# A change to a kernel

A Trainium2 kernel in raw Bass. Each change is traced through the code before it is run; then its result is given, and at the end why.

## The inputs

From the reference program:

~~~python
D_MODEL = 1024
BATCH = 1
SEQ = 256
DEPTH = 2
HEAD_DIM = 64
BRANCH_WIDTH = 512
N_BRANCH = 4
SSM_HEADS = 8
SSM_HEAD_DIM = 64
SSM_INNER = SSM_HEADS * SSM_HEAD_DIM
SSM_GROUPS = 2
SSM_STATE = 128
SSM_CONV = 4
SSM_CHUNK = 256
SSM_CONV_CH = SSM_INNER + 2 * SSM_GROUPS * SSM_STATE
FOX_HEADS = 8
MOBA_HEADS = 8
MOBA_BLOCK = 256
MOBA_TOPK = 3
MOBA_Q_BLOCK = 64
DSA_HEADS = 8
IDX_HEADS = 4
IDX_DIM = 64
DSA_TOPK = 256
Q_BLOCK = 128
ROPE_THETA = 10000.0
FFN_HIDDEN = -(-8 * D_MODEL // (3 * 256)) * 256
EPS = 1e-6
IN_SPLITS = (
    SSM_INNER, SSM_INNER, SSM_GROUPS * SSM_STATE, SSM_GROUPS * SSM_STATE, SSM_HEADS,
    FOX_HEADS * HEAD_DIM, FOX_HEADS * HEAD_DIM, FOX_HEADS * HEAD_DIM, FOX_HEADS,
    MOBA_HEADS * HEAD_DIM, MOBA_HEADS * HEAD_DIM, MOBA_HEADS * HEAD_DIM,
    DSA_HEADS * HEAD_DIM, DSA_HEADS * HEAD_DIM, DSA_HEADS * HEAD_DIM,
    IDX_HEADS * IDX_DIM, IDX_DIM, IDX_HEADS,
)
D_IN = sum(IN_SPLITS)
CTX_LEN = 256
GRID_W = 64
A_HEADS = 4
def setup_inputs(seed=0):
    out = dict(first_inputs(seed))
    for name, value in second_inputs(seed + 1).items():
        if name != "x":
            out[name + "_2"] = value
    return out
def setup_inputs(seed=0):
    import zlib
    import numpy as np
    out = dict(_drawn_inputs(seed))
    spreads = {}
    factors = {'b_gate': 4.639,
     'norm1_g_2': 3.804,
     'ln_v_g_2': 6.679,
     'ln_v_b_2': 8.0,
     'b_s_2': 8.0,
     'q_norm_g_2': 8.0,
     'k_norm_g_2': 8.0,
     'lam_q1_2': 3.173,
     'lam_k1_2': 197.168,
     'lam_q2_2': 6.094,
     'lam_k2_2': 189.168,
     'subln_g_2': 5.692,
     'conv_b_2': 8.0,
     'ln_c_g_2': 8.0,
     'ln_c_b_2': 37.693,
     'ffn_conv_b_2': 8.0,
     'norm2_g_2': 3.944}
    for name, (base, spread) in spreads.items():
        noise = np.random.default_rng([zlib.crc32(name.encode()), seed]).standard_normal(out[name].shape)
        drawn = base * np.exp(spread * noise) if base else spread * noise
        out[name] = jnp.asarray(drawn.astype(out[name].dtype))
    for name, factor in factors.items():
        out[name] = (out[name] * factor).astype(out[name].dtype)
    return out
~~~

## The kernel

This version passes the check below. Parts that the changes do not touch are left out, as marked.

~~~python
import math
from contextlib import ExitStack
import numpy as np
import concourse.bass as bass
from concourse import mybir
ALU = mybir.AluOpType
ACT = mybir.ActivationFunctionType
F32 = mybir.dt.float32
F32R = mybir.dt.float32r
AX_X = mybir.AxisListType.X
P = 128
D = 1024
KD = D // P
SEQ = 256
DEPTH = 2
EPS = 1e-6
NEG = -1e30
NW = 512
# ... lines 19 to 21 left out
C_Z, C_XBC, C_DT = 0, 512, 1536
# ... lines 23 to 34 left out
B_HEADS, B_V, B_QK = 4, 128, 64
C_Q, C_K, C_V, C_C = 512, 1024, 1536, 2048
IN_COLS = 2560
C_CONV = 31
PADC = C_CONV // 2
MODS = 6
RING_W, RING_S, AHEAD = 4, 4, 3
OPERAND_AT, OPERAND_STEP = 384, 512
SLAB_K = 2
# ... lines 44 to 46 left out
class Step:
    def __init__(self, kind, n=None, gain=None, x=None, sums0=None, out0=None, used=None, src=None, col=None,
                 waits=None, dst=None, kt=None, bank=None, hi=None, blocks=None, s=None, weight=None, layer=None, row=None,
                 w=None, act=None, tiles=None, banks=None, first=None, last=None, c=None, a=None, evac=None, turned=None,
# ... lines 51 to 57 stand in the diff
        self.w, self.act, self.tiles, self.banks, self.first, self.last, self.c, self.a, self.evac = w, act, tiles, banks, first, last, c, a, evac
        self.turned, self.ready, self.l, self.bank_t, self.xs, self.h, self.q, self.sums, self.ybanks = turned, ready, l, bank_t, xs, h, q, sums, ybanks
# ... lines 60 to 65 stand in the diff
        self.steps = []
        self.uses = [0] * 8
# ... lines 68 to 70 left out
        self.free = FREE_BANKS
        self.slabs = []
# ... lines 73 to 80 left out
    def misc(self):
        return self.bank(self.free[self.tick("free_turn") % len(self.free)])
# ... lines 83 to 90 left out
    def tick(self, name, n=1):
        self.count[name] = self.count.get(name, 0) + n
        return self.count[name]
    def now(self, name):
        return self.count.get(name, 0)
    def add(self, kind, **k):
        st = Step(kind=kind, **k)
        self.steps.append(st)
        return st
def warm(pl, n):
    return Step(kind="warm", n=n, waits=[("psum_free7", pl.uses[7])])
def drained(*banks):
    return [(f"psum_free{b}", k + 1) for b, k in banks]
# ... lines 104 to 111 left out
def weave(slabs, others):
    out, i = [], 0
    for at, st in others:
        while i < min(at, len(slabs)):
            out.append(slabs[i])
            i += 1
        out.append(st)
    return out + slabs[i:]
def riding(slabs, att, splits):
# ... lines 121 to 130 stand in the diff
            banks.append(pl.gemm_bank())
        for at, k in enumerate(order):
            n = min(SLAB_K, nk - k)
            last = at == len(order) - 1
            st = Step(kind="slab", s=len(pl.slabs), weight=weight, layer=layer, row=row0 + k, n=n, col=col0 + a, w=w,
                      act=act, kt=kt0 + k, tiles=tiles, banks=banks, first=at == 0, last=last, c=c, a=a, evac=evac,
                      turned=turned, **more)
            st.ready = []
            if c == 0 and hasdict:
# ... lines 140 to 151 stand in the diff
                    st.after = mod_ride(pl, pl.mod_bank)
                elif pl.mod_since % pl.mod_every == pl.mod_gap:
                    st.after = mod_reader(pl, pl.mod_bank)
            elif (pl.mod_queue or pl.mod_last) and tiles == 2 and st.s >= 3 * RING_W:
                if pl.mod_queue and at % 4 == 0 and at + 3 < len(order):
                    st.after = mod_ride(pl, pl.next_bank())
                elif at % 4 == 2:
                    st.after = mod_reader(pl, pl.next_bank())
    return steps
# ... lines 161 to 165 left out
    st = Step(kind="slab", s=len(pl.slabs), weight="w_mod_2", layer=l, c=c, evac="mod", mc=n, banks=[pl.bank(bank)],
              first=True, last=True, war=pl.mod_reads[n - 2] if n >= 2 else [])
    b, use = st.banks[0]
    st.used = (f"psum_full{b}", use + 1)
# ... lines 170 to 175 left out
    st = pl.mod_last.pop(0)
    l, c, part = st.layer, st.c, st.c // KD
    bk = pl.bank(bank)
    pl.mod_reads.append([(f"psum_full{bk[0]}", bk[1] + 1)])
    if part in (2, 5):
        return [Step(kind="mod_gate", l=l, c=c, mc=st.mc, gate=part // 3, j=c % KD, waits=drained(*st.banks), banks=[bk])]
    steps = [Step(kind="mod_cols", l=l, c=c, mc=st.mc, waits=drained(*st.banks), banks=[bk])]
    if part in (1, 4) and c % KD == KD - 1:
        steps.append(Step(kind="mod_gain", l=l, i=part // 3, waits=drained(bk)))
    return steps
def plan_first(pl):
    pl.mod_queue = [(i, c) for i in range(DEPTH) for c in MOD_COLS]
    for l in range(DEPTH):
        def split(src, col, waits, dst, kt, blocks=2):
# ... lines 190 to 194 left out
        def norm(g):
            n = pl.tick("norms")
            x0 = pl.now("x_new")
            if n > 1:
                pl.steps.append(warm(pl, 14))
            ss = [split("x", 256 * i, [("x_new", x0 - 2 + 2 * (i // 2))], "act", 2 * i) for i in range(4)]
            for st in ss:
                st.gain = g
            pl.steps += ss
            pl.add("norm", n=n, x=x0)
            return n, split_ready(ss)
# ... lines 206 to 212 left out
        nm, ready = norm(2 * l)
# ... lines 214 to 289 left out
        for st in moba:
# ... lines 291 to 298 left out
        first = len(pl.slabs)
# ... lines 300 to 303 left out
        for st in pl.slabs[first:]:
            st.pool = st.evac != "mod" and st.s % 3 == 0
        half = proj(3, 0, y[3])
# ... lines 307 to 311 left out
        nm, ready = norm(2 * l + 1)
        hidden, waiting, ups = [], [], {}
        pl.last_ffn, pl.x_ffn = len(pl.slabs), pl.now("x_new")
        for c, (a, w) in enumerate(widths(FFN)):
# ... lines 316 to 324 left out
            waiting = []
            for k in range(0, w, 2 * P):
                st = split("hb%d" % (f % 2), k, drained(*ups[c]), "hid", (a + k) // P, min(2, (w - k) // P))
                st.c = c
                waiting.append(st)
# ... lines 330 to 364 stand in the diff
        ct = Step(kind="cT", l=l, tiles=T, banks=[pl.misc(), pl.misc()])
        taps = [PADC] + [k for k in range(C_CONV) if k != PADC]
        wide = [Step(kind="c_taps", l=l, tiles=T, banks=ct.banks, n=taps[i:i + 4], last=i + 4 >= C_CONV)
# ... lines 368 to 370 left out
        for i, (g, tiles, at) in enumerate(((gq, T, 4), (gk, 4, 12))):
            more = dict(l=l, i=i, tiles=tiles, waits=landed(g), sq0=pl.now("qk_sq"))
# ... lines 373 to 376 left out
        gelu = Step(kind="gelu", l=l, tiles=T, waits=landed(ga))
        def ln(col, g, waits):
            n = pl.tick("lns")
# ... lines 380 to 388 stand in the diff
        units = [(t, h) for t in range(T) for h in range(B_HEADS)]
# ... lines 390 to 392 left out
        pl.turns = (0, 1)
# ... lines 394 to 421 left out
        pl.mod_queue = [(l, c) for c in MOD_GATES[0]]
        stream = mod_ride(pl, pl.gemm_turn()) + mod_ride(pl, pl.gemm_turn())
        for i in range(2, KD + 2):
# ... lines 425 to 430 left out
            if i == 4:
                cback = Step(kind="cback", l=l, tiles=T, banks=[pl.gemm_bank() for i in range(T // 2)])
                cln = ln(C_C, 2, drained(*cback.banks))
# ... lines 434 to 437 left out
        pl.turns = (0, 1, 2, 3)
        order = [0, 1, 6, 7, 2, 3, 4, 5]
        cols = [0, P] + [C_Q + P * i for i in range(4)] + [C_C, C_C + P]
        done = {0: drained(*agate.banks), 6: [("csilu_out", l + 1)], 2: [("subln_out", subs[-1].n)]}
# ... lines 442 to 450 stand in the diff
                    if summed:
# ... lines 452 to 465 stand in the diff
        pl.mod_every = 0
        pl.turns = (0, 1, 2, 3)
# ... lines 468 to 470 left out
SUB_EXP = 10
# ... lines 472 to 474 left out
def build(nc, A, out, second=True):
    pl = Planner()
# ... lines 477 to 479 left out
    pl.steps = [one for st in pl.steps for one in [st] + st.after]
    slabs, dense = pl.slabs, pl.dense
# ... lines 482 to 487 stand in the diff
        sems = {}
        def sem(name):
            if name not in sems:
                sems[name] = ctx.enter_context(nc.semaphore(name))
            return sems[name]
        def need(eng, waits):
            for name, value in waits:
                if value > 0:
                    eng.wait_ge(sem(name), value)
        def fill(eng, bank):
            need(eng, [(f"psum_free{bank[0]}", bank[1])])
        def filled(eng, bank):
            need(eng, [(f"psum_full{bank[0]}", bank[1] + 1)])
        def full(bank):
            return sem(f"psum_full{bank[0]}")
        def free(bank):
            return sem(f"psum_free{bank[0]}")
        wraw = sb("wraw", [P, RING_W, SLAB_K, NW])
        whi = sb("whi", [P, RING_S, SLAB_K, NW], F32R)
        wlo = sb("wlo", [P, RING_S, SLAB_K, NW], F32R)
# ... lines 508 to 511 left out
        sums = sb("sums", [P, 2])
# ... lines 513 to 517 left out
        stream = sb("stream", [P, 2])
# ... lines 519 to 524 stand in the diff
        modT = sb("modT", [P, DEPTH, MODS * KD, 2])
        modg = sb("modg", [P, DEPTH, 2, KD, 2])
# ... lines 527 to 531 left out
        psum = ctx.enter_context(nc.psum_tensor("psum", [P, 8, 512], F32))
# ... lines 533 to 553 left out
        bias = sb("bias", [P, 2, NW], F32, one)
# ... lines 555 to 585 left out
        def stationary(act, kt, t, lo):
            if act == "act":
                return (act_l if lo else act_h)[:, kt, t * P:(t + 1) * P]
            if act == "hid":
                return (hid_l if lo else hid_h)[:, kt, t * P:(t + 1) * P]
            if act == "act2":
                return (act2_l if lo else act2_h)[:, kt, t * P:(t + 1) * P]
            if act == "hid2":
                return (hid2_l if lo else hid2_h)[:, kt, t * P:(t + 1) * P]
            o = 4 if act == "y1" else 0
            return (y_l if lo else y_h)[:, o + kt, t * P:(t + 1) * P]
# ... lines 597 to 613 left out
        def bank3(bk, n=2):
            return psum[:, bk[0], 0:n * SEQ].rearrange("p (k n) -> p k n", k=n)
        one.close()
        two = ctx.enter_context(ExitStack())
        act2_h = sb("act2_h", [P, KD, 4 * P], F32R, two)
        act2_l = sb("act2_l", [P, KD, 4 * P], F32R, two)
        gates2 = sb("gates2", [P, 2, 2, D], F32, two)
        with ExitStack() as own:
            hid2_h = sb("hid2_h", [P, KF, 4 * P], F32R, own)
# ... lines 623 to 630 stand in the diff
        wsT = sb("wsT", [P, 4, P], F32, two)
# ... lines 632 to 637 left out
        held = sb("held", [P, 4 * 4], F32, two)
# ... lines 639 to 647 left out
        mt = cacc
# ... lines 649 to 666 left out
        def tap_views(st, b, k):
            n, d = st.tiles * P, k - PADC
# ... lines 669 to 674 stand in the diff
            eng.tensor_tensor(wlo[:, i, 0:st.n, 0:st.w], wraw[:, st.s % RING_W, 0:st.n, 0:st.w],
                              whi[:, i, 0:st.n, 0:st.w].bitcast(F32), ALU.subtract).then_inc(sem(st.split[0]), 1)
# ... lines 677 to 726 left out
                                     ).then_inc(sem("ctx_landed"), 16)
# ... lines 728 to 750 left out
            sp.wait_ge(sem("x_new"), pl.now("x_new"))
# ... lines 752 to 754 left out
        def _(pool):
            steps = taps_done = 0
            def done(ins):
                nonlocal steps
                steps += 1
                ins.then_inc(sem("pool_step"), 1)
                pool.wait_ge(sem("pool_step"), steps)
            def rstds(out, ssq, width, ready):
                done(pool.tensor_scalar(out, ssq, 1.0 / width, EPS, ALU.mult, ALU.add))
                pool.tensor_tensor(out, out, minus_half[:, 0:out.shape[1]], ALU.pow).then_inc(sem(ready), 1)
            pool.memset(condm[:, :, :], 0.0).then_inc(sem("cond_zero"), 1)
# ... lines 766 to 773 stand in the diff
                        m = scr[:, t, st.j * NW:(st.j + 1) * NW]
# ... lines 775 to 778 left out
                if st.kind == "postnorm":
                    pool.wait_ge(sem("post_sums"), 4 * (st.n + 1))
                    done(pool.tensor_tensor(psums[:, :, 0], psums[:, :, 0], psums[:, :, 1], ALU.add))
# ... lines 782 to 790 stand in the diff
                        v = ssq[:, t * 16 + st.i * 8:t * 16 + st.i * 8 + 8]
# ... lines 792 to 796 left out
                if st.kind == "c_taps_slow":
                    need(pool, drained(*st.banks))
# ... lines 799 to 837 left out
        def _(act):
            taps_done = 0
            def round_slab(s):
                if s >= len(slabs) or slabs[s].evac == "mod":
                    return
                st, d = slabs[s], slabs[s].d
                act.wait_ge(sem(f"slab_landed{s % RING_W}"), 16 * (s // RING_W + 1))
                if d >= RING_S:
# ... lines 846 to 851 stand in the diff
                if st.kind == "norm" and st.n == 1:
                    for s in range(1, AHEAD):
# ... lines 854 to 861 stand in the diff
                        act.wait_ge(sem("rstd_ready"), st.i)
                        filled(act, st.banks[0])
                        nc.scalar.activation(U[:, 0, st.a:st.a + st.w], psum[:, st.banks[0][0], 0:st.w],
                                             ACT.Copy, scale=rstd[:, 0:1]).then_inc(free(st.banks[0]), 1)
                    if st.evac == "gate":
                        for t in range(2):
                            need(act, drained(st.banks[t]))
# ... lines 869 to 887 left out
                    if st.evac == "p":
                        for t in range(st.tiles):
                            filled(act, st.banks[t])
                            nc.scalar.activation(p[:, t, st.col:st.col + st.w], psum[:, st.banks[t][0], 0:st.w],
                                                 ACT.Copy).then_inc(free(st.banks[t]), 1)
                    if st.evac == "ffg":
                        for j, bk in enumerate(st.banks):
                            need(act, drained(bk))
                            v = ft[:, j, 0:st.tiles * P]
                            nc.scalar.activation(v, v, ACT.Silu).then_inc(sem("ffn_silu"), 1)
                    if st.evac == "ffv":
                        for j, bk in enumerate(st.banks):
                            need(act, drained(bk))
# ... lines 901 to 928 stand in the diff
                    nc.scalar.activation(act2_h[:, st.k, 0:n], psum[:, st.bank[0], 0:n], ACT.Copy
                                         ).then_inc(sem("split2_hi"), 1)
                if st.kind == "qk_sums":
                    need(act, st.waits)
                    for t in range(st.tiles):
                        need(act, [("qk_ssq", st.sq0 + max(0, t - 1))])
                        a = C_Q + st.i * 512
                        nc.scalar.activation(sq[:, t % 2, 0:512], p[:, t, a:a + 512], ACT.Square).then_inc(sem("qk_sq"), 1)
# ... lines 937 to 1077 left out
        def _(dve):
# ... lines 1079 to 1083 left out
            def settle():
                dve.wait_ge(sem("dve_step"), steps)
# ... lines 1086 to 1091 stand in the diff
            split_slab(0)
            for st in pl.steps:
                if st.kind == "norm" and st.n == 1:
                    for s in range(1, AHEAD):
                        split_slab(s)
# ... lines 1097 to 1104 stand in the diff
                        dve.wait_ge(sem("rstd_ready"), st.i)
                        filled(dve, st.banks[1])
# ... lines 1107 to 1133 left out
                    if st.evac == "up":
                        need(dve, drained(*st.silu) + st.war)
                        for t in range(2):
                            filled(dve, st.banks[t])
                            dve.scalar_tensor_tensor(hb[:, st.f % 2, t, 0:st.w], psum[:, st.banks[t][0], 0:st.w],
# ... lines 1139 to 1152 stand in the diff
                            filled(dve, bk)
                            kb, n = st.col // P + j, st.tiles * P
# ... lines 1155 to 1187 left out
                if st.kind == "mod_gain":
                    need(dve, st.waits)
                    i = st.i
# ... lines 1191 to 1218 stand in the diff
                    dve.tensor_tensor(act2_l[:, st.k, 0:n], psum[:, st.bank[0], 0:n], act2_h[:, st.k, 0:n].bitcast(F32),
                                      ALU.subtract).then_inc(free(st.bank), 1)
# ... lines 1221 to 1377 left out
                                                     x[:, t, a:a + NW], ALU.mult, ALU.add).then_inc(sem("x_new"), 1)
# ... lines 1379 to 1564 left out
        def _(pe):
            def dot(out, lhsT, rhs, start=True, stop=True):
# ... lines 1567 to 1572 stand in the diff
                    pe.wait_ge(sem("consts_landed"), 16 * CONSTS)
                if st.kind == "slab" and st.evac == "mod":
# ... lines 1575 to 1579 left out
                    for k in range(KD):
# ... lines 1581 to 1621 stand in the diff
                        dot(psum[:, 7, 0:P], ident[:, :], ident[:, :])
                if st.kind == "mod_cols":
                    need(pe, st.waits)
                    fill(pe, st.banks[0])
                    dot(psum[:, st.banks[0][0], 0:2], modrow[:, st.mc % 2, :], stream[:, :]).then_inc(full(st.banks[0]), 1)
                if st.kind == "mod_gate":
# ... lines 1628 to 1633 left out
                    ins.then_inc(full(bk), 1)
# ... lines 1635 to 1642 stand in the diff
                    fill(pe, st.bank)
                    for t in range(st.tiles):
                        ins = turn(psum[:, st.bank[0], t * P:(t + 1) * P], p[:, t, st.col:st.col + P])
                    ins.then_inc(full(st.bank), 1)
# ... lines 1647 to 1826 left out
    rows = np.zeros((P, 2))
# ... lines 1828 to 1835 left out
    cols = np.concatenate([f["conv_w"], f["conv_b"][:, None]], 1)
# ... lines 1837 to 1868 left out
~~~

## The check

Each version is built for the chip and then run in the instruction-level simulator with its race detector on. The run must end, and the outputs must be finite and agree with the reference within bounds. A version can fail by a data race, a semaphore race, a deadlock, NaN or inf, wrong values, a read of memory that it has not written, or a refusal by the build. The simulator fills memory that was never written with NaN and refuses most reads of bytes that still belong to an earlier tile. The race detector takes semaphore waits and drains, with what follows from them, as order. Queue order serves between TensorE's matmuls and transposes, except in the row-tile case below; on another engine it does not order a compute instruction's write after an earlier compute instruction's read, whatever the distance. It also counts as data races, when nothing orders them, two engines on one PSUM bank and 32-partition quadrant, reads included; two matmuls from different row tiles of one tiling mode into one bank and quadrant; and two Pool instructions in which different Q7 cores both read or both write the same 16 partitions, the cores being counted from each operand's start partition. A wait on an engine's compute instruction covers its earlier compute instructions. Most reads of SBUF or PSUM bytes last written under another tensor's name are refused, padding included.

## Change 1, to the kernel above

~~~diff
--- before.py
+++ after.py
@@ -51,7 +51,7 @@
                  ready=None, l=None, bank_t=None, xs=None, h=None, q=None, sums=None, ybanks=None, heads=None, g=None, br=None,
                  j=None, vcol=None, qt=None, mix=None, x0=None, f=None, war=None, silu=None, mc=None, gate=None, i=None,
                  k=None, lo=None, halves=None, sq0=None, ssq0=None, t=None, k0=None, sq=None, n0=None, pool=False, split=None,
-                 d=None, after=()):
+                 d=None, parts=None, rest=None, after=()):
         self.kind = kind
         self.n, self.gain, self.x, self.sums0, self.out0, self.used, self.src, self.col, self.waits = n, gain, x, sums0, out0, used, src, col, waits
         self.dst, self.kt, self.bank, self.hi, self.blocks, self.s, self.weight, self.layer, self.row = dst, kt, bank, hi, blocks, s, weight, layer, row
@@ -60,6 +60,7 @@
         self.heads, self.g, self.br, self.j, self.vcol, self.qt, self.mix, self.x0, self.f = heads, g, br, j, vcol, qt, mix, x0, f
         self.war, self.silu, self.mc, self.gate, self.i, self.k, self.lo, self.halves, self.sq0 = war, silu, mc, gate, i, k, lo, halves, sq0
         self.ssq0, self.t, self.k0, self.sq, self.n0, self.pool, self.split, self.d = ssq0, t, k0, sq, n0, pool, split, d
+        self.parts, self.rest, self.rounds = parts, rest, []
         self.after = list(after)
 class Planner:
     def __init__(self):
@@ -121,10 +122,12 @@
     heads = [n for n, st in enumerate(att) if st.kind == "attn_v"]
     return (slabs[:1] + att[:1] + slabs[1:2] + interleave(slabs[2:-3], att[1:heads[-1]]) + slabs[-3:-2] + att[heads[-1]:]
             + slabs[-2:-1] + splits + slabs[-1:])
-def gemm(pl, weight, layer, act, tiles, nk, col0, width, evac, row0=0, kt0=0, ready=(), turned=False, order=None, **more):
+def gemm(pl, weight, layer, act, tiles, nk, col0, width, evac, row0=0, kt0=0, ready=(), turned=False, order=None, parts=None, early=0, late=0,
+         **more):
     steps = []
     order = order or range(0, nk, SLAB_K)
     hasdict = isinstance(ready, dict)
+    held = []
     for c, (a, w) in enumerate(widths(width)):
         banks = []
         for _ in range(w // P if turned else tiles):
@@ -140,12 +143,22 @@
                 st.ready = [w for i in range(n) for w in ready.get(k + i, [])]
             elif c == 0 and at == 0:
                 st.ready = list(ready)
+            if c == 0 and at < early or a + w == width and at >= len(order) - late:
+                st.parts = parts
+                held.append(Step(kind="slab_rest", rest=st))
+                if isinstance(ready, list) and c == 0:
+                    st.ready, held[-1].ready = ([w for i in range(n) for w in half.get(k + i, [])] for half in ready)
+            elif isinstance(ready, list) and c == 0 and early:
+                st.ready = [w for half in ready for i in range(n) for w in half.get(k + i, [])]
             b, use = banks[-1]
             st.used = (f"psum_full{b}", use + 1) if last else ("slab_used", pl.tick("slab_used"))
             pl.slabs.append(st)
             st.d = len(pl.dense)
             pl.dense.append(st)
             steps.append(st)
+            if held and (last or c == 0 and at == early - 1):
+                steps += held
+                held = []
             if pl.mod_every:
                 pl.mod_since += 1
                 if pl.mod_queue and pl.mod_since % pl.mod_every == 0:
@@ -330,35 +343,54 @@
             hidden += waiting
         out = gemm(pl, "w_ffn_out", l, "hid", 2, KF, 0, D, "mix", ready=split_ready(hidden))
         pl.steps += weave(out, [(3, st) for st in waiting])
+        pl.last_out = out
         postnorm(2 * l + 1, out)
 def plan_second(pl):
     assert not pl.mod_queue and not pl.mod_last
     pl.mod_bank, pl.mod_gap, pl.turns = 7, 2, (0, 1, 2, 3)
+    def ending(root, splits):
+        last = pl.steps.pop()
+        pl.steps += [root, last] + splits[:2] + [Step(kind="res_rest", rest=last.rest)]
+        return []
     for l in range(DEPTH):
         T = 4 if l == 0 else 2
         pl.x_start[l] = pl.now("x_new")
-        def norm(i, tiles, summed):
-            n = pl.tick("norms2")
-            if not summed:
-                pl.tick("norm2_sums", 2 * tiles)
-            pl.add("norm2", n=n, tiles=tiles, x=pl.now("x_new"), sums=pl.now("norm2_sums"), first=not summed)
-            out = pl.tick("xn_out", tiles)
-            pl.steps.append(warm(pl, 40 if l == i == 0 else 24))
-            ss = [Step(kind="modsplit", l=l, i=i, k=k, tiles=tiles, bank=pl.misc(), waits=[("xn_out", out)],
-                       hi=pl.tick("split2_hi"), lo=pl.tick("mod_lo"),
-                       halves=[("mod_half", pl.tick("mod_half"))] if tiles == 4 else []) for k in range(KD)]
-            return {st.k: [("mod_lo", st.lo)] for st in ss}, between(ss)
+        def norm(i, tiles, sums, first=False, each=False):
+            n = pl.tick("roots2")
+            root = Step(kind="norm2", n=n, tiles=tiles, x=pl.now("x_new"), sums=sums, first=first)
+            out = pl.tick("xn_out", len(tiles))
+            ss = [Step(kind="modsplit", l=l, i=i, k=k, tiles=tiles, bank=pl.misc(), waits=[("xn_out", out)], lo=pl.tick("mod_lo"),
+                       q=pl.tick("mod_half"), last=each or k == KD - 2) for k in range(0, KD, 2)]
+            return root, ss, {st.k + i: [("mod_lo", st.lo)] for st in ss for i in range(2)}
         def between(ss):
-            return [(0, st) for st in ss[:5]] + [(1, st) for st in ss[5:7]] + [(2, st) for st in ss[7:]]
-        ready, ss = norm(0, 4, l > 0)
+            return [(0, st) for st in ss[:4]] + [(1, st) for st in ss[4:6]] + [(2, st) for st in ss[6:]]
+        lat, ctx = [0, 1], [2, 3]
+        now = pl.now("norm2_sums")
+        if l == 0:
+            end = pl.steps.pop()
+            at = pl.steps.index(pl.last_out[10])
+            root, c, of_ctx = norm(0, ctx, pl.tick("norm2_sums", 4), each=True)
+            pl.steps[at:at] = [Step(kind="ctx_sums", n=now)]
+            at = pl.steps.index(pl.last_out[14])
+            pl.steps[at:at] = [root]
+            root, a, of_lat = norm(0, lat, pl.tick("norm2_sums", 4), first=True)
+            pl.steps += c[:2] + [end]
+            ss = [(1, c[2]), (1, c[3]), (2, root), (3, a[0]), (3, a[1]), (4, a[2]), (5, a[3])]
+            ready = [of_ctx, of_lat]
+        else:
+            root, a, ready = norm(0, lat, now - 2)
+            ss = ending(root, a)
+            root, b, of_ctx = norm(0, ctx, now)
+            ss += [(1, a[2]), (2, a[3]), (2, root), (4, b[0]), (4, b[1]), (5, b[2]), (6, b[3])]
         pl.first_slab[l] = len(pl.slabs)
-        def project(col, tiles, ready=()):
-            return gemm(pl, "w_in_2", l, "act2", tiles, KD, col, NW, "p", ready=ready)
+        def project(col, tiles, ready=(), **more):
+            return gemm(pl, "w_in_2", l, "act2", tiles, KD, col, NW, "p", ready=ready, **more)
         def landed(*products):
             return drained(*[b for g in products for b in g[-1].banks])
-        gq = project(C_Q, T, ready)
+        gq = project(C_Q, T, ready, parts=[ctx, lat], early=3 if l == 0 else 0)
         gc = project(C_C, T)
-        gk = project(C_K, 4)
+        gk = project(C_K, 4, of_ctx if l else ())
+        moved = len(gq) - KD // SLAB_K
         ga = project(0, T)
         gv = project(C_V, 4)
         cglu = Step(kind="cglu", l=l, tiles=T, waits=landed(gc))
@@ -380,9 +412,10 @@
             more = dict(l=l, tiles=T, col=col, g=g, n=n, sq=pl.tick("ln_sq", T), waits=waits)
             return Step(kind="ln", **more), Step(kind="ln_scale", **more)
         aln = ln(A_W, 0, [("gelu_out", l + 1)])
-        others = ss + [(8, cglu), (9, ct)] + list(zip((9, 10, 11, 12, 16, 17, 18, 19), wide))
+        others = [(8, cglu), (9, ct)] + list(zip((9, 10, 11, 12, 16, 17, 18, 19), wide))
         others += [(10 + n, st) for n, st in enumerate(slow)]
         others += qk + [(16, qkt), (16, gelu), (18, aln[0]), (19, aln[1])]
+        others = ss + [(at + moved, st) for at, st in others]
         others.sort(key=lambda v: v[0])
         pl.steps += weave(gq + gc + gk + ga + gv, others)
         att, subs, pending = [], [], []
@@ -442,9 +475,9 @@
         ss = [Step(kind="ysplit", l=l, k=k, col=cols[k], tiles=T, bank=pl.misc(), waits=done.get(k, []),
                    hi=pl.tick("split2_hi")) for k in order]
         def residual(weight, act, nk, g, ready, summed, others=(), order=None):
-            out = gemm(pl, weight, l, act, T, nk, 0, D, "res", ready=ready, g=g, order=order)
+            out = gemm(pl, weight, l, act, T, nk, 0, D, "res", ready=ready, g=g, order=order, parts=[lat, ctx],
+                       late=3 if T == 4 else 0)
             for st in out:
-                st.first = st.first
                 if st.last:
                     st.x0, st.sums, st.l = pl.now("x_new"), pl.now("norm2_sums"), summed
                     pl.tick("x_new", T)
@@ -452,14 +485,26 @@
                         pl.tick("norm2_sums", T)
             pl.steps += weave(out, others)
         residual("w_out_2", "act2", KD, 0, {st.k: drained(st.bank) for st in ss}, True, between(ss), order[::SLAB_K])
-        ready, ss = norm(1, T, True)
+        now = pl.now("norm2_sums")
+        if T == 4:
+            root, a, ready = norm(1, lat, now - 2)
+            ss = ending(root, a)
+            root, b, of_ctx = norm(1, ctx, now)
+            ready = [ready, of_ctx]
+            ss += [(1, a[2]), (2, a[3]), (2, root), (3, b[0]), (3, b[1]), (4, b[2]), (5, b[3])]
+        else:
+            hot = warm(pl, 24)
+            root, a, ready = norm(1, lat, now)
+            pl.steps += [root, hot]
+            ss = [(0, a[0]), (0, a[1]), (1, a[2]), (2, a[3])]
         pl.mod_queue, pl.mod_every, pl.mod_since = [(l, c) for c in MOD_GATES[1]], 5, 0
         base = pl.now("hid_lo")
         pl.turns, pl.gemm_banks = tuple(range(7)), 0
         for c, (a, w) in enumerate(widths(FFN)):
             n0 = pl.now("hid_lo")
             for weight, evac in (("w_gate_2", "ffg"), ("w_val_2", "ffv")):
-                pl.steps += weave(gemm(pl, weight, l, "act2", T, KD, a, w, evac, ready=ready, turned=True, n0=n0), ss)
+                pl.steps += weave(gemm(pl, weight, l, "act2", T, KD, a, w, evac, ready=ready, turned=True, n0=n0,
+                                       parts=[lat, ctx], early=3 if T == 4 and c == 0 and weight == "w_gate_2" else 0), ss)
                 ready = ss = ()
             pl.tick("hid_lo", w // P)
         assert not pl.mod_queue and not pl.mod_last
@@ -482,6 +527,16 @@
     for st in dense:
         name = "slab_split_pool" if st.pool else "slab_split"
         st.split = (name, pl.tick(name))
+    used, waiting = -1, []
+    for st in pl.steps:
+        if st.kind == "slab":
+            waiting.append(st.s + AHEAD)
+        if st.kind in ("slab", "slab_rest"):
+            while waiting and (waiting[0] >= len(slabs) or slabs[waiting[0]].evac == "mod" or slabs[waiting[0]].d - RING_S <= used):
+                st.rounds.append(waiting.pop(0))
+            of = st.rest or st
+            if of.evac != "mod" and (st.rest or not st.parts):
+                used = of.d
     with ExitStack() as ctx:
         def sb(name, shape, dt=F32, stack=ctx):
             return stack.enter_context(nc.sbuf_tensor(name, shape, dt))
@@ -519,6 +574,8 @@
         cond = sb("cond", [P, KD, 2])
         condm = sb("condm", [P, KD, 32])
         modrow = sb("modrow", [P, 2, P])
+        rstd4 = sb("rstd4", [P, 4])
+        diag = sb("diag", [P, 4, P])
         sums4 = sb("sums4", [P, 4, 2])
         junk = sb("junk", [P, NW], mybir.dt.bfloat16)
         cols2 = sb("cols2", [P, DEPTH, COLS2])
@@ -623,8 +680,6 @@
             hid2_l = sb("hid2_l", [P, KF, 4 * P], F32R, own)
             ft = sb("ft", [P, 4, 4 * P], F32, own)
         p = sb("p", [P, 4, IN_COLS], F32, two)
-        rstd4 = sb("rstd4", [P, 4], F32, two)
-        diag = sb("diag", [P, 4, P], F32, two)
         kT = sb("kT", [P, B_HEADS, 4 * P], F32, two)
         qT = sb("qT", [P, B_HEADS, 4 * P], F32, two)
         rows2 = sb("rows2", [P, ROWS2], F32, two)
@@ -669,6 +724,11 @@
             o, src = (c[:, b, 0:n].rearrange("p (s n) -> p s n", n=SEQ) for c in (cacc, cin))
             to, fr = slice(max(0, -d), SEQ - max(0, d)), slice(max(0, d), SEQ + min(0, d))
             return o[:, :, to], src[:, :, fr], ctap(st.l, b, k)
+        def turned_rows(st):
+            m = p[:, 3, 0:2 * NW] if st.l == st.i == 0 else mt[:, :, :].rearrange("p a n -> p (a n)")
+            m = m[:, (st.lo % 2) * NW:(st.lo % 2 + 1) * NW].rearrange("p (k n) -> p k n", k=2)
+            a = st.tiles[0] * P
+            return m, lambda rows: rows[:, st.k:st.k + 2, a:a + SEQ]
         def lower_halves(eng, st):
             eng.wait_ge(sem("slab_rounded"), st.d + 1)
             i = st.d % RING_S
@@ -766,8 +826,9 @@
             done(pool.memset(minus_half[:, :], -0.5))
             pool.wait_ge(sem("consts_landed"), 16 * CONSTS)
             for st in pl.steps:
-                if st.kind == "slab" and st.s + AHEAD < len(slabs) and slabs[st.s + AHEAD].pool:
-                    lower_halves(pool, slabs[st.s + AHEAD])
+                for s in st.rounds:
+                    if s < len(slabs) and slabs[s].pool:
+                        lower_halves(pool, slabs[s])
                 if st.kind == "slab" and st.evac == "proj" and st.last and st.br:
                     for t in range(2):
                         need(pool, drained(st.banks[t]))
@@ -782,9 +843,9 @@
                     rstds(prstd[:, :], psums[:, :, 0], D, "prstd_ready")
                 if st.kind == "norm2":
                     pool.wait_ge(sem("norm2_sums"), st.sums)
-                    n = st.tiles
-                    done(pool.tensor_tensor(rstd4[:, 0:n], sums4[:, 0:n, 0], sums4[:, 0:n, 1], ALU.add))
-                    rstds(rstd4[:, 0:n], rstd4[:, 0:n], D, "rstd2_ready")
+                    r = slice(st.tiles[0], st.tiles[-1] + 1)
+                    done(pool.tensor_tensor(rstd4[:, r], sums4[:, r, 0], sums4[:, r, 1], ALU.add))
+                    rstds(rstd4[:, r], rstd4[:, r], D, "rstd2_ready")
                 if st.kind == "qk_sums":
                     for t in range(st.tiles):
                         pool.wait_ge(sem("qk_ssq"), st.sq0 + t + 1)
@@ -846,6 +907,12 @@
                     need(act, [dense[d - RING_S].used])
                 nc.scalar.activation(whi[:, d % RING_S, 0:st.n, 0:st.w], wraw[:, s % RING_W, 0:st.n, 0:st.w],
                                      ACT.Copy).then_inc(sem("slab_rounded"), 1)
+            def residual_squares(st, tiles):
+                for t in tiles:
+                    act.wait_ge(sem("x_new"), st.x0 + t + 1)
+                    need(act, [("norm2_sums", st.sums + max(0, t - 1))])
+                    nc.scalar.activation(ft[:, 2 + t % 2, :], x[:, t, st.a:st.a + st.w], ACT.Square,
+                                         accum_out=sums4[:, t, st.c:st.c + 1]).then_inc(sem("norm2_sums"), 1)
             act.wait_ge(sem("start_landed"), 16 * 3)
             round_slab(0)
             for st in pl.steps:
@@ -854,8 +921,9 @@
                         round_slab(s)
                 if st is conv_first:
                     act.wait_ge(sem("params_landed"), 16 * PARAMS)
+                for s in st.rounds:
+                    round_slab(s)
                 if st.kind == "slab":
-                    round_slab(st.s + AHEAD)
                     if not st.last:
                         continue
                     if st.evac == "u":
@@ -901,28 +969,35 @@
                             nc.scalar.activation(hid2_h[:, st.col // P + j, 0:st.tiles * P], ft[:, j, 0:st.tiles * P],
                                                  ACT.Copy).then_inc(sem("hid_hi"), 1)
                     if st.evac == "res" and st.l:
-                        for t in range(st.tiles):
-                            act.wait_ge(sem("x_new"), st.x0 + t + 1)
-                            need(act, [("norm2_sums", st.sums + max(0, t - 1))])
-                            nc.scalar.activation(ft[:, 2 + t % 2, :], x[:, t, st.a:st.a + st.w], ACT.Square,
-                                                 accum_out=sums4[:, t, st.c:st.c + 1]).then_inc(sem("norm2_sums"), 1)
+                        residual_squares(st, st.parts[0] if st.parts else range(st.tiles))
+                if st.kind == "res_rest" and st.rest.l:
+                    residual_squares(st.rest, st.rest.parts[1])
                 if st.kind == "cond":
                     act.wait_ge(sem("cond_zero"), 1)
                     act.wait_ge(sem("params_landed"), 16 * PARAMS)
                     nc.scalar.activation(condm[:, :, 0:2], cond[:, :, :], ACT.Silu).then_inc(sem("cond_silu"), 1)
-                if st.kind == "norm2":
-                    if st.first:
-                        act.wait_ge(sem("ctx_landed"), 16)
-                        for i, (t, c) in enumerate(((2, 0), (2, 1), (3, 0), (3, 1), (0, 0), (1, 0), (0, 1), (1, 1))):
-                            need(act, [("x_new", st.x + i - 7)] if t < 2 else [])
-                            need(act, [("norm2_sums", i)])
-                            nc.scalar.activation(junk[:, :], x[:, t, c * NW:(c + 1) * NW], ACT.Square,
-                                                 accum_out=sums4[:, t, c:c + 1]).then_inc(sem("norm2_sums"), 1)
+                if st.kind == "ctx_sums":
+                    act.wait_ge(sem("ctx_landed"), 16)
+                    for i, (t, c) in enumerate(((2, 0), (2, 1), (3, 0), (3, 1))):
+                        need(act, [("norm2_sums", st.n + i)])
+                        nc.scalar.activation(junk[:, :], x[:, t, c * NW:(c + 1) * NW], ACT.Square,
+                                             accum_out=sums4[:, t, c:c + 1]).then_inc(sem("norm2_sums"), 1)
+                if st.kind == "norm2" and st.first:
+                    for i, (t, c) in enumerate(((0, 0), (1, 0), (0, 1), (1, 1))):
+                        need(act, [("x_new", st.x + i - 3), ("norm2_sums", st.sums + i - 4)])
+                        nc.scalar.activation(junk[:, :], x[:, t, c * NW:(c + 1) * NW], ACT.Square,
+                                             accum_out=sums4[:, t, c:c + 1]).then_inc(sem("norm2_sums"), 1)
                 if st.kind == "modsplit":
-                    need(act, st.halves + drained(st.bank))
-                    n = st.tiles * P
-                    nc.scalar.activation(act2_h[:, st.k, 0:n], mt[:, st.k % 2, 0:n], ACT.Copy
-                                         ).then_inc(sem("split2_hi"), 1)
+                    m, h = turned_rows(st)
+                    act.wait_ge(sem("mod_ready"), 2 * st.l + st.i + 1)
+                    act.wait_ge(sem("mod_half"), st.q)
+                    need(act, [("mod_lo", st.lo - 2)])
+                    i, k = st.tiles[0] // 2, st.k + 1
+                    nc.scalar.activation(m[:, 1, :], psum[:, st.bank[0], SEQ:2 * SEQ], ACT.Identity,
+                                         scale=modg[:, st.l, st.i, k, i:i + 1], bias=modT[:, st.l, 24 * st.i + k, i:i + 1]
+                                         ).then_inc(sem("mod_own"), 1)
+                    act.wait_ge(sem("mod_own"), st.q)
+                    nc.scalar.activation(h(act2_h), m, ACT.Copy).then_inc(free(st.bank), 1)
                 if st.kind == "ysplit":
                     filled(act, st.bank)
                     n = st.tiles * P
@@ -1086,6 +1161,21 @@
             def split_slab(s):
                 if s < len(slabs) and slabs[s].evac != "mod" and not slabs[s].pool:
                     lower_halves(dve, slabs[s])
+            def residual_sum(st, tiles):
+                for t in tiles:
+                    bk = st.banks[t]
+                    filled(dve, bk)
+                    need(dve, [("x_new", st.x0 + max(0, t - 1))])
+                    r, c = ft[:, t % 2, 0:st.w], slice(st.a, st.a + st.w)
+                    dve.tensor_tensor(r, psum[:, bk[0], 0:st.w], gates2[:, st.g, t // 2, c], ALU.mult
+                                      ).then_inc(free(bk), 1)
+                    need(dve, drained(bk))
+                    dve.tensor_tensor(x[:, t, c], x[:, t, c], r, ALU.add).then_inc(sem("x_new"), 1)
+            def lower_rows(st):
+                m, h = turned_rows(st)
+                need(dve, drained(st.bank))
+                dve.tensor_tensor(h(act2_l), m, h(act2_h).bitcast(F32), ALU.subtract).then_inc(sem("mod_lo"), 1)
+            held_rows = None
             step(dve.memset(work[:, :, :], 0.0))
             settle()
             dve.wait_ge(sem("start_landed"), 16 * 3)
@@ -1097,8 +1187,9 @@
                 if st is conv_first:
                     dve.wait_ge(sem("consts_landed"), 16 * CONSTS)
                     dve.wait_ge(sem("params_landed"), 16 * PARAMS)
+                for s in st.rounds:
+                    split_slab(s)
                 if st.kind == "slab":
-                    split_slab(st.s + AHEAD)
                     if not st.last:
                         continue
                     if st.evac == "u":
@@ -1139,14 +1230,7 @@
                                                      rstd[:, t:t + 1], gate[:, st.f % 2, t, 0:st.w], ALU.mult, ALU.mult
                                                      ).then_inc(free(st.banks[t]), 1)
                     if st.evac == "res":
-                        for t, bk in enumerate(st.banks):
-                            filled(dve, bk)
-                            need(dve, [("x_new", st.x0 + max(0, t - 1))])
-                            r, c = ft[:, t % 2, 0:st.w], slice(st.a, st.a + st.w)
-                            dve.tensor_tensor(r, psum[:, bk[0], 0:st.w], gates2[:, st.g, t // 2, c], ALU.mult
-                                              ).then_inc(free(bk), 1)
-                            need(dve, drained(bk))
-                            dve.tensor_tensor(x[:, t, c], x[:, t, c], r, ALU.add).then_inc(sem("x_new"), 1)
+                        residual_sum(st, st.parts[0] if st.parts else range(st.tiles))
                     if st.evac == "ffg":
                         need(dve, [("hid_lo", st.n0)])
                         for j, bk in enumerate(st.banks):
@@ -1191,28 +1275,28 @@
                     dve.scalar_tensor_tensor(modg[:, st.l, i], modT[:, st.l, 24 * i + KD:24 * i + 2 * KD, :], 1.0,
                                              ng(st.l)[:, i, :].unsqueeze(2).to_broadcast([P, KD, 2]), ALU.add, ALU.mult
                                              ).then_inc(sem("mod_ready"), 1)
+                if st.kind == "res_rest":
+                    residual_sum(st.rest, st.rest.parts[1])
                 if st.kind == "norm2":
-                    need(dve, [("x_new", st.x)])
                     dve.wait_ge(sem("ctx_landed"), 16)
                     dve.wait_ge(sem("rstd2_ready"), st.n)
-                    for t in range(st.tiles):
+                    for t in st.tiles:
                         dve.tensor_scalar(diag[:, t, :], ident[:, :], rstd4[:, t:t + 1], None, ALU.mult
                                           ).then_inc(sem("xn_out"), 1)
                 if st.kind == "modsplit":
+                    m, h = turned_rows(st)
+                    i = st.tiles[0] // 2
                     dve.wait_ge(sem("mod_ready"), 2 * st.l + st.i + 1)
                     filled(dve, st.bank)
                     need(dve, [("mod_lo", st.lo - 2)])
-                    for i in range(st.tiles // 2):
-                        ins = dve.tensor_scalar(mt[:, st.k % 2, i * SEQ:(i + 1) * SEQ],
-                                                psum[:, st.bank[0], i * SEQ:(i + 1) * SEQ],
-                                                modg[:, st.l, st.i, st.k, i:i + 1],
-                                                modT[:, st.l, 24 * st.i + st.k, i:i + 1], ALU.mult, ALU.add)
-                        ins.then_inc(free(st.bank) if i == st.tiles // 2 - 1 else sem("mod_half"), 1)
-                    n = st.tiles * P
-                    for k in [st.k - 1] * (st.k > 0) + [st.k] * (st.k == KD - 1):
-                        dve.wait_ge(sem("split2_hi"), st.hi + k - st.k)
-                        dve.tensor_tensor(act2_l[:, k, 0:n], mt[:, k % 2, 0:n], act2_h[:, k, 0:n].bitcast(F32),
-                                          ALU.subtract).then_inc(sem("mod_lo"), 1)
+                    dve.tensor_scalar(m[:, 0, :], psum[:, st.bank[0], 0:SEQ], modg[:, st.l, st.i, st.k, i:i + 1],
+                                      modT[:, st.l, 24 * st.i + st.k, i:i + 1], ALU.mult, ALU.add).then_inc(sem("mod_half"), 1)
+                    if held_rows:
+                        lower_rows(held_rows)
+                    held_rows = st
+                    if st.last:
+                        lower_rows(st)
+                        held_rows = None
                 if st.kind == "ysplit":
                     n = st.tiles * P
                     dve.wait_ge(sem("split2_hi"), st.hi)
@@ -1567,6 +1651,40 @@
                 return nc.tensor.matmul(out, lhsT, rhs, start=start, stop=stop)
             def turn(out, src):
                 return nc.tensor.transpose(out, src, ident[:, :])
+            def products(st, part):
+                i = st.d % RING_S
+                for t in range(st.tiles) if part is None else st.parts[part]:
+                    bk = st.banks[t]
+                    if st.first:
+                        fill(pe, bk)
+                    out = psum[:, bk[0], 0:st.w]
+                    for k in range(st.n):
+                        hi = stationary(st.act, st.kt + k, t, False)
+                        lo = stationary(st.act, st.kt + k, t, True)
+                        dot(out, hi, whi[:, i, k, 0:st.w], st.first and k == 0, False)
+                        dot(out, hi, wlo[:, i, k, 0:st.w], False, False)
+                        ins = dot(out, lo, whi[:, i, k, 0:st.w], False, st.last and k == st.n - 1)
+                    if st.last:
+                        ins.then_inc(full(bk), 1)
+                if not st.last and part != 0:
+                    ins.then_inc(sem("slab_used"), 1)
+            def turned_products(st, part):
+                i = st.d % RING_S
+                tiles = range(st.tiles) if part is None else st.parts[part]
+                cols = slice(tiles[0] * P, (tiles[-1] + 1) * P)
+                for j, bk in enumerate(st.banks):
+                    if st.first and part != 1:
+                        fill(pe, bk)
+                    out = psum[:, bk[0], cols]
+                    for k in range(st.n):
+                        hi, lo = (w[:, i, k, j * P:(j + 1) * P] for w in (whi, wlo))
+                        dot(out, hi, act2_h[:, st.kt + k, cols], st.first and k == 0 and part != 1, False)
+                        dot(out, hi, act2_l[:, st.kt + k, cols], False, False)
+                        ins = dot(out, lo, act2_h[:, st.kt + k, cols], False, st.last and k == st.n - 1)
+                    if st.last and part != 0:
+                        ins.then_inc(full(bk), 1)
+                if not st.last and part != 0:
+                    ins.then_inc(sem("slab_used"), 1)
             pe.wait_ge(sem("start_landed"), 16 * 3)
             for st in pl.steps:
                 if st is conv_first:
@@ -1581,41 +1699,13 @@
                         r = 32 * (k % 4)
                         ins = dot(psum[r:r + 32, bk[0], 0:P], condm[:, k, :], w[:, k * P:(k + 1) * P], k < 4, k >= 4)
                     ins.then_inc(full(bk), 1)
-                elif st.kind == "slab" and st.turned:
-                    need(pe, st.ready)
-                    need(pe, [st.split])
-                    i, n = st.d % RING_S, st.tiles * P
-                    for j, bk in enumerate(st.banks):
-                        if st.first:
-                            fill(pe, bk)
-                        out = psum[:, bk[0], 0:n]
-                        for k in range(st.n):
-                            hi, lo = (w[:, i, k, j * P:(j + 1) * P] for w in (whi, wlo))
-                            dot(out, hi, act2_h[:, st.kt + k, 0:n], st.first and k == 0, False)
-                            dot(out, hi, act2_l[:, st.kt + k, 0:n], False, False)
-                            ins = dot(out, lo, act2_h[:, st.kt + k, 0:n], False, st.last and k == st.n - 1)
-                        if st.last:
-                            ins.then_inc(full(bk), 1)
-                    if not st.last:
-                        ins.then_inc(sem("slab_used"), 1)
                 elif st.kind == "slab":
                     need(pe, st.ready)
                     need(pe, [st.split])
-                    i = st.d % RING_S
-                    for t, bk in enumerate(st.banks):
-                        if st.first:
-                            fill(pe, bk)
-                        out = psum[:, bk[0], 0:st.w]
-                        for k in range(st.n):
-                            hi = stationary(st.act, st.kt + k, t, False)
-                            lo = stationary(st.act, st.kt + k, t, True)
-                            dot(out, hi, whi[:, i, k, 0:st.w], st.first and k == 0, False)
-                            dot(out, hi, wlo[:, i, k, 0:st.w], False, False)
-                            ins = dot(out, lo, whi[:, i, k, 0:st.w], False, st.last and k == st.n - 1)
-                        if st.last:
-                            ins.then_inc(full(bk), 1)
-                    if not st.last:
-                        ins.then_inc(sem("slab_used"), 1)
+                    (turned_products if st.turned else products)(st, 0 if st.parts else None)
+                elif st.kind == "slab_rest":
+                    need(pe, st.ready or [])
+                    (turned_products if st.rest.turned else products)(st.rest, 1)
                 if st.kind == "warm":
                     need(pe, st.waits)
                     for i in range(st.n):
@@ -1635,8 +1725,10 @@
                 if st.kind == "modsplit":
                     need(pe, st.waits)
                     fill(pe, st.bank)
-                    for t in range(st.tiles):
-                        ins = dot(psum[:, st.bank[0], t * P:(t + 1) * P], x[:, t, st.k * P:(st.k + 1) * P], diag[:, t, :])
+                    for i in range(2):
+                        for t in st.tiles:
+                            o = i * SEQ + (t - st.tiles[0]) * P
+                            ins = dot(psum[:, st.bank[0], o:o + P], x[:, t, (st.k + i) * P:(st.k + i + 1) * P], diag[:, t, :])
                     ins.then_inc(full(st.bank), 1)
                 if st.kind == "ysplit":
                     need(pe, st.waits)
~~~

### Trace

1. Hunks in order.
- `Step` gains `parts`, `rest`, `rounds`.
- `gemm` gains `parts/early/late`. Some slabs run one tile half now and the other in a `slab_rest` step.
- `plan_second`: `norm` becomes per-half roots plus four two-block `modsplit`s. `ending` puts the root and two modsplits beside the last rest. Context sums and one root move into the first pass's last gemm.
- `residual` gets `late=3`; the FFN gets `early=3`.
- `build` plans `st.rounds`.
- `rstd4` and `diag` move to the persistent stack (16 + 2048 bytes per partition).
- `turned_rows` gives a staging view `m`, in `p[:,3]` or `mt`.
- Pool, ACT, DVE and PE bodies follow. Semaphores: `mod_half`, new `mod_own`, `mod_lo`, `xn_out`, `norm2_sums`, `rstd2_ready`.

2. `gemm`, early case, layer 0 `gq`: four slabs, `parts=[ctx, lat]`. Steps are s0, s1, s2, rest0, rest1, rest2, s3. Is `ready` handled? It is a list of two dicts. For at<3, `st.ready, held[-1].ready` take one dict each; s3 takes both. Comprehension variables do not leak into `w`. `landed(gq)` reads `g[-1].banks`, and `g[-1]` is s3, a real slab. This closes.

3. Late case: width 1024 is two columns. In the second, the last three slabs are held, giving s0, p0 of s1, s2, s3, then rest1 to rest3. `slab_used` is ticked in slab order and incremented `if not st.last and part != 0`, so the order agrees. The last slab's `used` is tile 3's bank, which rest3 fills.

4. Can the ring deadlock? Slab s+3 reuses the slot of dense d-1, and a round is put off until `slabs[...].d - RING_S <= used`. Early case: s0 rounds s3; s4 and s5 wait; rest1 sees used = d0 and rounds s4; rest2 rounds s5; s3 rounds s6. s3 was rounded before PE needs it. Late case: s4 is rounded at s1, s5 at rest2, s6 at rest3, all before the next gemm. ACT's wait at rest2 is for rest1's increment, already ahead in PE's stream. Unsplit slabs give d(s+3)-4 <= d(s)-1, so they round where they did before.

5. Turned halves share one bank. Part 0 starts with `st.first and k == 0 and part != 1`; part 1 never starts. The Trainium skill's PSUM page says the first-flag clears the whole bank's written bits on the quadrants the matmul writes, and an unflagged write overwrites where the bit is clear. Part 1's columns are disjoint (256:512 against 0:256) and its first write comes after part 0's, so it overwrites, then accumulates. No second clear occurs. Only the last rest or the full s3 raises `psum_full`.

6. Weave at layer 0: c0, c1, end | s0, c2, c3, s1, root, s2, a0, a1, rest0, a2, rest1, a3, rest2, s3. s0 needs c0; s1 needs c1; s2 needs c2. The c steps carry `each=True`, so DVE lowers at once. rest0 needs a0, lowered during a1; rest1 needs a1, lowered during a2; rest2 needs a2, lowered in a3, which also lowers itself. s3 needs c3 and a3. No cycle.

7. Layer 1: ending gives root, rest, a0, a1, res_rest; then s0, a2, s1, a3, root, s2, s3, b0, b1, ... `gk` starts at index 8 and waits for `of_ctx`, b3 being at 6; `gc` has two latent tiles only. FFN at T=4: s0, a2, s1, a3, root, s2, b0, b1, rest0, b2, rest1, b3, rest2, s3. The same reasoning closes it. `ending` needs the last step to be the rest; the `w_down_2` call is left out, and nothing printed appends after it.

8. `modsplit` counts. `mod_half`, `mod_own` and `mod_lo` rise once per step in creation order, which is execution order. DVE reads `psum[...,0:SEQ]` and increments `mod_half`; ACT waits for it before reading the other half, so the bank is never shared. ACT writes `m[:,1]`, waits `mod_own`, then copies `m` and increments free. `lower_rows` waits `drained(st.bank)`, covering both writes. Reuse of a parity waits `mod_lo >= lo-2`, and that lowering itself followed ACT's copy. This closes. `split2_hi` is now ticked and raised by `ysplit` alone.

9. Sums. Context: `ctx_sums` with n=0 raises 1 to 4; the root waits 4. Latent: `st.sums`=8, waits 4+i, and `x_new` up to `st.x`. Later, column 0 adds 4, column 1 latent 2, so `now - 2` is exact for latent and `now` for context. DVE's removed `x_new` wait: `rstd2_ready` follows `norm2_sums`, which follows ACT's `x_new` waits, so PE's read of `x` is still ordered. `rstd2_ready` counts roots in order. Pool writes only slice `r`.

10. Is `act2` overwritten while rest products read it? `w_out_2` rests read tiles 2 and 3; a0 and a1 write columns 0:256. Latent reads precede a0 on PE, and ACT's write follows a0's matmuls through DVE's `mod_half`. The b steps write columns 256:512 after rest3. Disjoint or ordered. DVE's context `residual_sum` touches `x` tiles 2 and 3 while PE reads tiles 0 and 1.

11. Staging at layer 0: `p[:,3,0:1024]`. `gq`'s evacuation writes `p[:,3,512:1024]` only after s3's bank is full, and s3 waits for a3's `mod_lo`; the reads are done. `ga`, which writes columns from 0, is later.

12. `ft` spans the region of the closed `own`. Context residuals use it while a0 and a1 write `mt`. Do `cacc` and `ft` overlap? `ft` lies at 90112 to 98304 bytes from `p`'s start; `p`, `kT` and `qT` end at 57344. The lines that place `cacc` are left out, so this stays open. PE's earlier `hid2` reads are ordered before a0.

13. c0 and c1 write `act2` and `p[:,3]` before the first pass's last `postnorm`, while the first-pass stack lies beneath. PE reads are covered by c0's own matmuls, and DVE's earlier ones by `mod_half` for ACT's writes. What `postnorm` still reads is placed in left-out lines. The choice of `p[:,3]` in place of `mt` exactly for `st.l == st.i == 0` fits a layout in which `mt` would hit live bytes, but it proves nothing.

14. Other operands. Identity with per-partition scale and bias from SBUF is legal on ACT with a PSUM input. Index `24*st.i + k` with k = st.k+1 matches block 1. `between` for `ysplit`: order 0,1,6,7 | 2,3 | 4,5 against slabs 0, 6, 2, 4; each is ready in time. The 2064 bytes add to the first pass's peak only; its total cannot be formed. `hot` waits on bank 7's uses at its creation.

15. Weighing: rings, counts, banks and flags all close. The riskiest new access seen is `m` shared by DVE and ACT, closed by `need(dve, drained(st.bank))` with `mod_lo >= lo-2`. The remainder is aliasing of c0's writes with first-pass buffers and of `mt` with `ft`, where a fault would be a data race or a refused read. No printed line shows one. The forecast is a pass.

Verdict before the run: it passes the check (chance of passing: 71 in 100).

### Result

The version passed the check.

## Why change 1 passed

A near version failed with a data race:

~~~text
RaceCondition: Single-core race (core 0)
WRITE(diag) without proper synchronization with prior op READ(hid2_h) which is PE instruction #8561, but this WRITE is only synchronized with PE instructions through #8548.
Prior Instruction I-21519 :  PE Matmult out=[dt.float32@psum_set+1024:[[4096, 128], [1, 512]]] in=[dt.float32r@whi_set+1024:[[4096, 128], [1, 512]], dt.float32r@hid2_h_set+10496:[[11264, 128], [1, 128]]] start_tensor_calc=False stop_tensor_calc=False tile_size=(128, 128) tile_position=(0, 0) 
[cut]
~~~

From that version to this one:

~~~diff
--- before.py
+++ after.py
@@ -575,4 +575,6 @@
         condm = sb("condm", [P, KD, 32])
         modrow = sb("modrow", [P, 2, P])
+        rstd4 = sb("rstd4", [P, 4])
+        diag = sb("diag", [P, 4, P])
         sums4 = sb("sums4", [P, 4, 2])
         junk = sb("junk", [P, NW], mybir.dt.bfloat16)
@@ -679,6 +681,4 @@
             ft = sb("ft", [P, 4, 4 * P], F32, own)
         p = sb("p", [P, 4, IN_COLS], F32, two)
-        rstd4 = sb("rstd4", [P, 4], F32, two)
-        diag = sb("diag", [P, 4, P], F32, two)
         kT = sb("kT", [P, B_HEADS, 4 * P], F32, two)
         qT = sb("qT", [P, B_HEADS, 4 * P], F32, two)
~~~

The weak place is the second layer's start, where `ending` issues `[root, last]`. The root's DVE write of `diag` waits for `rstd2_ready`, which follows the latent sums and so only tiles 0 and 1 of the final `w_down_2` slab. PE may still be in that slab's `slab_rest`, reading tiles 2 and 3 of `hid2_h`.

In the near version `rstd4` and `diag` stood after `p` in `two`, over the closed `own`. `p` takes 40960 bytes. Without padding `diag` starts at 40976, and its row for tile 1 covers 41488 to 42000. The message's read, `hid2_h_set+10496` in elements, is block 20, tile 2, from byte 41984, inside `hid2_h`'s 45056. The two share bytes. The message says the write is ordered only through PE #8548, while the read is #8561. The writer's line is cut; likely it is this `norm2`.

`diag = sb("diag", [P, 4, P])` beside `modrow` now gives `diag` and `rstd4` bytes of their own. The `modsplit` writes are safe otherwise: a0's matmuls follow the rest on PE, and DVE waits for that bank. The deciding rule comes from the code's placement and the message: a wait on PE covers PE's earlier instructions, not its later ones.

On a chip. No chip run of this version is shown, and a pass in the simulator leaves that open.

The trace in hindsight. The forecast was right. No step decided it on the real risk: step 1 listed the move of `rstd4` and `diag`, and no later step asked what they would have overlapped. Step 12 came nearest with "PE's earlier `hid2` reads are ordered before a0", which is true, but the root's `diag` write comes before a0. Step 15 therefore named `m` instead.

Step 14 had no support for "only" in "The 2064 bytes add to the first pass's peak only": `own` now starts after them too, so `ft`'s end rises as well, and whether that end sets the second pass's peak depends on left-out lines.

Steps 12 and 13 rested on left-out placements, and step 7 on the left-out `w_down_2` call; the pass settles these doubts for the simulator.

To carry over. When a change starts the next phase's first writes before the last phase's final reads are done, check each early-written buffer for bytes it shares with a closed scope, and whether its wait covers those last reads.
